# A change to a kernel

A Trainium2 kernel in raw Bass. Each change is traced through the code before it is run; then its result is given, and at the end why.

## The inputs

From the reference program:

~~~python
D_MODEL = 1024
BATCH = 1
SEQ = 128
DEPTH = 2
DEC_BATCH = 1
DEC_SEQ = 1024
PAST_LEN = 128
GRID_W = 64
N_BRANCH = 3
NA_HEADS = 8
NA_HEAD_DIM = 64
NA_WIDTH = NA_HEADS * NA_HEAD_DIM
NA_WIN_ROWS = 8
NA_WIN_COLS = 16
FNET_GROUPS = 4
FNET_GROUP_DIM = 128
FNET_WIDTH = FNET_GROUPS * FNET_GROUP_DIM
DIFF_HEADS = 4
DIFF_QK_DIM = 64
DIFF_V_DIM = 2 * DIFF_QK_DIM
DIFF_WIDTH = DIFF_HEADS * DIFF_V_DIM
BRANCH_WIDTH = 512
IN_WIDTH = 4 * NA_WIDTH + 2 * FNET_WIDTH + 4 * DIFF_WIDTH + N_BRANCH * D_MODEL
ROPE_BASE = 10000.0
EPS = 1e-6
Q_BLOCK = 128
NEG_INF = -1e30
kernel_name = "hybrid_diffusion_na_fnet_diffattn_step"
F32 = jnp.float32
_drawn_inputs = setup_inputs
def setup_inputs(seed: int = 0) -> dict:
    key = jax.random.key(seed)
    ks = jax.random.split(key, 24)
    n = jax.random.normal
    D = D_MODEL
    return {
        "x_prompt": n(ks[0], (BATCH, SEQ, D), F32),
        "x_sample": n(ks[1], (DEC_BATCH, DEC_SEQ, D), F32),
        "cache_na_k": n(ks[2], (DEC_BATCH, DEPTH, NA_HEADS, PAST_LEN, NA_HEAD_DIM), F32),
        "cache_na_v": n(ks[3], (DEC_BATCH, DEPTH, NA_HEADS, PAST_LEN, NA_HEAD_DIM), F32),
        "cache_diff_k": n(ks[4], (DEC_BATCH, DEPTH, DIFF_HEADS, PAST_LEN, 2 * DIFF_QK_DIM), F32),
        "cache_diff_v": n(ks[5], (DEC_BATCH, DEPTH, DIFF_HEADS, PAST_LEN, DIFF_V_DIM), F32),
        "c": n(ks[6], (DEC_BATCH, D), F32),
        "c_ctx": n(ks[7], (D,), F32),
        "norm_g": 1.0 + 0.02 * n(ks[8], (DEPTH, D), F32),
        "w_mod": 0.5 * D ** -0.5 * n(ks[9], (DEPTH, D, 3 * D), F32),
        "b_mod": 0.01 * n(ks[10], (DEPTH, 3 * D), F32),
        "w_in": D ** -0.5 * n(ks[11], (DEPTH, D, IN_WIDTH), F32),
        "na_rpb": 0.1 * n(ks[12], (DEPTH, NA_HEADS, 2 * NA_WIN_ROWS - 1, 2 * NA_WIN_COLS - 1), F32),
        "fnet_w": FNET_WIDTH ** -0.5 * n(ks[13], (DEPTH, FNET_WIDTH, FNET_WIDTH), F32),
        "diff_lq1": 0.1 * n(ks[14], (DEPTH, DIFF_QK_DIM), F32),
        "diff_lk1": 0.1 * n(ks[15], (DEPTH, DIFF_QK_DIM), F32),
        "diff_lq2": 0.1 * n(ks[16], (DEPTH, DIFF_QK_DIM), F32),
        "diff_lk2": 0.1 * n(ks[17], (DEPTH, DIFF_QK_DIM), F32),
        "diff_subln_g": 1.0 + 0.02 * n(ks[18], (DEPTH, DIFF_V_DIM), F32),
        "w_branch": BRANCH_WIDTH ** -0.5 * n(ks[19], (DEPTH, N_BRANCH, BRANCH_WIDTH, D), F32),
        "w_out": D ** -0.5 * n(ks[20], (DEPTH, D, D), F32),
        "final_g": 1.0 + 0.02 * n(ks[21], (D,), F32),
    }
def setup_inputs(seed=0):
    import zlib
    import numpy as np
    out = dict(_drawn_inputs(seed))
    spreads = {}
    factors = {'cache_na_k': 6.031,
     'cache_na_v': 5.075,
     'cache_diff_k': 4.796,
     'cache_diff_v': 4.496,
     'norm_g': 2.93,
     'b_mod': 4.14,
     'na_rpb': 39.32,
     'diff_lq1': 4.379,
     'diff_lk1': 5.297,
     'diff_lq2': 4.386,
     'diff_lk2': 6.101,
     'diff_subln_g': 8.0,
     'final_g': 7.519}
    for name, (base, spread) in spreads.items():
        noise = np.random.default_rng([zlib.crc32(name.encode()), seed]).standard_normal(out[name].shape)
        drawn = base * np.exp(spread * noise) if base else spread * noise
        out[name] = jnp.asarray(drawn.astype(out[name].dtype))
    for name, factor in factors.items():
        out[name] = (out[name] * factor).astype(out[name].dtype)
    return out
~~~

## The kernel

This version passes the check below. Parts that the changes do not touch are left out, as marked.

~~~python
import math
from collections import namedtuple
import numpy as np
import concourse.bass as bass
from concourse import mybir
F32 = mybir.dt.float32
F32R = mybir.dt.float32r
ALU = mybir.AluOpType
ACT = mybir.ActivationFunctionType
AX = mybir.AxisListType
P = 128
DEPTH = 2
D = 1024
KT = D // P
TL = 1024
TC = 128
T = TL + TC
TILES = T // P
LT = TL // P
CH = 384
NC = T // CH
PAST = 128
GW = 64
FIN_GROUPS = ((0, 2), (2, 6), (6, TILES))
WIN = 8
HEADS = 4
BW = 512
BK = BW // P
EPS = 1e-6
MODS = 3 * KT
# ... lines 31 to 40 stand in the diff
    at = {"na": (0, 2, 4, 6), "df": (11, 14, 16, 18)}[ph][p]
    out = []
    for kind in kinds:
        if kind == "g":
            out.append(("g", l, "", at))
            at += 1
        else:
            out.append((kind, l, ph, p + 1))
    return out
def plan():
    out = []
    for l in range(DEPTH):
        for ph in ("na", "fn", "df"):
            if ph == "fn":
                out += [(r, l, ph, m) for r in "uzw" for m in range(HEADS)]
                continue
            out += [(r, l, ph, 0) for r in "qkv"]
            for p in range(HEADS):
                out += [("z", l, ph, p)] + fillers(l, ph, p)
        out += [("b", l, "", i) for i in range(3 * KT)]
        out += [("o", l, "", m) for m in range(KT)]
    return out
def in_units(c):
    return c[0] in "qkvg" or (c[0] == "z" and c[2] != "fn")
STREAM = plan()
CHUNK = {c: i for i, c in enumerate(STREAM)}
SPLIT = STREAM
SPLIT_NO = {c: i for i, c in enumerate(SPLIT)}
JOBS = [c for c in SPLIT if not in_units(c) and c[0] != "o"]
JOB_NO = {c: i for i, c in enumerate(JOBS)}
# ... lines 71 to 73 left out
JOB_BEFORE = {c: next((x for x in JOBS[i - 1::-1] if bank_group(x) == bank_group(c)), None) if i else None
              for i, c in enumerate(JOBS)}
UNIT_JOBS = [c for c in SPLIT if in_units(c)]
UNIT_NO = {c: i for i, c in enumerate(UNIT_JOBS)}
PLAIN_NO = {c: i for i, c in enumerate(c for c in UNIT_JOBS if c[0] != "z")}
ZGATE_NO = {c: i for i, c in enumerate(c for c in UNIT_JOBS if c[0] == "z")}
def gate_no(c):
    return c[1] * 3 * KT + c[3]
def na_steps(l, p):
    units = [(c, n) for c in fillers(l, "na", p) for n in range(NC)]
    more, steps = len(units) - TILES, []
    for t in range(TILES):
        steps.append([units.pop(0) for _ in range(2 if t < more else 1)])
# ... lines 87 to 89 left out
def df_steps(l, h):
# ... lines 91 to 93 left out
    for t in range(TILES):
        steps.append([units.pop(0) for _ in range(2 if t in two else 1)])
    return steps
def df_banks(h, y, x):
    units, turned, out = [y, x, y, x], [], []
    for t, of in enumerate(df_steps(0, h)[1:]):
        two, pv = len(of) > 1, t % 2 or t == LT
        units += [x, y][:len(of)]
        turned.append(y)
        out.append(x if two else y)
# ... lines 104 to 112 left out
def unit_banks():
    banks, before = {}, {}
    for l in range(DEPTH):
        for ph in ("na", "df"):
            order = [((r, l, ph, 0), n, 3 * i + n if i < 2 else (6, 7, 0)[n]) for i, r in enumerate("qkv") for n in range(NC)]
            for p in range(HEADS):
                z = ("z", l, ph, p)
                if ph == "na":
                    order += [(z, n, 2 + n % 2) for n in range(NC)]
                    order += [(c, n, 2 + (i + 1) % 2) for i, (c, n) in enumerate(sum(na_steps(l, p), []))]
# ... lines 123 to 148 left out
def build(nc, x_in, cache_na_k, cache_na_v, cache_diff_k, cache_diff_v, cvec, norm_g, w_mod,
          b_mod, w_in, rpb, fnet_w, lams, subln_g, w_branch, w_out, final_g, rope, dft_c, dft_x, dft_t,
          y_out, new_na_k, new_na_v, new_diff_k, new_diff_v, xs_dram, outs_dram, gates_dram):
    base = (nc.sbuf_base + 31) // 32 * 32
    TB = T * 4
    TILE_B = P * 4
# ... lines 155 to 162 left out
    keep = Place(base)
    hhi = keep("hhi", [P, KT, T], F32R)
    hlo = keep("hlo", [P, KT, T], F32R)
    wraw = keep("wraw", [P, 2, KT, P])
    whi = keep("whi", [P, 2, KT, P], F32R)
    wlo = keep("wlo", [P, 2, KT, P], F32R)
    ident = keep("ident", [P, P])
    ones = keep("ones", [P, P])
    eps = keep("eps", [P, 1])
    gcol = keep("gcol", [P, DEPTH, KT])
    fgcol = keep("fgcol", [P, KT])
    bcol = keep("bcol", [P, DEPTH, MODS])
    subg = keep("subg", [P, DEPTH])
    modr = keep("modr", [P, MODS, 2])
    mul_a = keep("mul_a", [P, KT, 2])
    mul_g = keep("mul_g", [P, KT, 2])
    neglam = keep("neglam", [P, DEPTH])
    lprod = keep("lprod", [P, DEPTH, 2])
    lexp = keep("lexp", [P, DEPTH, 2])
    cth = keep("cth", [P, KT, 2])
    craw = keep("craw", [P, KT, 2])
    y0 = keep.at
    arena0 = y0 + KT * TB
    TK = T + PAST
    pl = Place(arena0)
    xT = pl("xT", [P, KT, T])
    ysum = nc.alloc_sbuf_tensor_at("ysum", [P, KT, T], F32, offset=arena0)
    sq = pl("sq", [P, 2, T])
    rstd = pl("rstd", [P, T])
    tn = pl("tn", [P, 2, T])
    mrow = pl("mrow", [P, 2, MOD_GROUP * P])
    assert pl.at <= nc.sbuf_usable_end
    wmod0 = [nc.alloc_sbuf_tensor_at(f"wmod{i}", [P, MOD_GROUP, KT, P], F32, offset=a)
             for i, a in enumerate((y0, y0 + KT * MOD_GROUP * TILE_B, base + KT // 2 * TB, base + (KT + KT // 2) * TB))]
    pl = Place(y0)
    raw_at = pl.at
    qraw = pl("qraw", [P, T])
    kraw = pl("kraw", [P, TK])
    vT = pl("vT", [P, T])
    high_at = pl.at
    qh = pl("qh", [P, T], F32R)
    ql = pl("ql", [P, T], F32R)
    kh = pl("kh", [P, TK], F32R)
    kl = pl("kl", [P, TK], F32R)
    vhi = pl("vhi", [P, TILES + 1, P], F32R)
    vlo = pl("vlo", [P, TILES + 1, P], F32R)
    vraw = pl("vraw", [P, P])
    gst_at = pl.at
    gst = pl("gst", [P, T])
    zs_at = pl.at
    zs = pl("zs", [P, T])
    obuf = pl("obuf", [P, T])
    stat = pl("stat", [P, 2, 8])
    na_at = pl.at
    gst2 = pl("gst2", [P, T])
    bias_free = pl.at
    bias = pl("bias", [P, 2, 2, BIAS_W])
    mraw = pl("mraw", [P, KT, P])
    sn = pl("sn", [P, 2, 4 * P])
    pth = pl("pth", [P, 2, 4, 2, P], F32R)
    ptl = pl("ptl", [P, 2, 4, 2, P], F32R)
    csilp = pl("csilp", [P, KT, 32])
    mrow4 = pl("mrow4", [P, P])
    fold4 = pl("fold4", [P, 2])
# ... lines 227 to 248 left out
    tab_t.append(pl("tab_t3", [P, 4, HK + 2]))
    tab_x = pl("tab_x", [P, 2, P])
    uT = pl("uT", [P, 2, T])
    fout = nc.alloc_sbuf_tensor_at("fout", [P, 2, T], F32, offset=pl.at - 2 * TB)
    f_tiles = [high_at + k * TB for k in range(6)] + [pl.at, pl.at + TB]
    low = Place(high_at + 6 * TB)
# ... lines 255 to 257 left out
    pl.at += 2 * TB
    ft = pl("ft", [P, T])
    xcs.append(pl("xcs1", [P, 2, P]))
# ... lines 261 to 269 left out
    def branch_tiles(name, first):
        return [nc.alloc_sbuf_tensor_at(f"{name}{k}", [P, T], F32R, offset=a) for k, a in enumerate(first)]
    fhi, flo = branch_tiles("fhi", f_tiles[:HEADS]), branch_tiles("flo", f_tiles[HEADS:])
    omh = [branch_tiles("omh0", (high_at, high_at + 2 * TB, base, base + TB)),
           branch_tiles("omh1", [base + (4 + k) * TB for k in range(BK)]),
           branch_tiles("omh2", [y0 + k * TB for k in range(BK)])]
    oml = [branch_tiles("oml0", (high_at + TB, high_at + 3 * TB, base + 2 * TB, base + 3 * TB)),
           branch_tiles("oml1", [base + (8 + k) * TB for k in range(BK)]),
           branch_tiles("oml2", [y0 + (BK + k) * TB for k in range(BK)])]
    pl = Place(arena0 + KT * TB)
# ... lines 280 to 287 left out
    res_at = [y0 + i * 2 * KT * TILE_B for i in range(4)] + [arena0 + KT * TB + i * 2 * KT * TILE_B for i in range(2)]
    wres_hi = [nc.alloc_sbuf_tensor_at(f"wres_hi{i}", [P, KT, P], F32R, offset=a) for i, a in enumerate(res_at)]
    wres_lo = [nc.alloc_sbuf_tensor_at(f"wres_lo{i}", [P, KT, P], F32R, offset=a + KT * TILE_B) for i, a in enumerate(res_at)]
# ... lines 291 to 295 left out
    early = [nc.alloc_sbuf_tensor_at(f"early{k}", [P, T], F32, offset=a)
             for k, a in enumerate((raw_at, raw_at + TB, raw_at + 2 * TB, zs_at))]
    def branch_raw(i):
        return early[i][:] if i < BK else oraw[:, i % 2, :]
    lamraw = nc.alloc_sbuf_tensor_at("lamraw", [P, DEPTH, 4, 64], F32, offset=y0 + 2 * KT * MOD_GROUP * TILE_B)
    lammul = nc.alloc_sbuf_tensor_at("lammul", [P, DEPTH, 2, 64], F32, offset=y0 + 2 * KT * MOD_GROUP * TILE_B + DEPTH * 4 * 64 * 4)
    ps = nc.alloc_psum_tensor("ps", [P, 8, 512], F32)
# ... lines 303 to 307 left out
    names = """setup_load m_load0 m_load1 m_load2 m_load3 x_in0 x_in1 x_in2 x_in3 mrow_done mrow_copied mod_folded mod_added ones_ready setup_done sq_paired sq_summed w_load0 w_load1 w_hi w_lo w_used
# ... lines 309 to 315 left out
    S = namedtuple("Semaphores", names)(*[nc.alloc_semaphore(n) for n in names])
    w_load, o_load, x_load = (S.w_load0, S.w_load1), (S.o_load0, S.o_load1), (S.x_load0, S.x_load1, S.x_load2, S.x_load3)
    m_load = (S.m_load0, S.m_load1, S.m_load2, S.m_load3)
# ... lines 319 to 359 left out
    with nc.Block() as block:
        @block.sync
        def _(sp):
# ... lines 363 to 387 left out
                if kind == "g":
                    sp.wait_ge(*unit_evac(c, NC - 1))
                    src = na_gates[p % 2] if p < GATES_NA else gst
                    sp.dma_start(gates_dram[p], src[:]).then_inc(S.g_store, 16)
                if kind in "kv":
                    out = {"na": (new_na_k, new_na_v), "df": (new_diff_k, new_diff_v)}[ph]["kv".index(kind)]
                    src = kraw[:, TL + PAST:] if kind == "k" else vT[:, TL:]
                    sp.wait_ge(*unit_evac(c, NC - 1))
                    sp.dma_start(out[l, p], src).then_inc(S.k_store, 16)
            def mod_to(n_end):
                while mods[0] < n_end:
                    i = mods[0]
                    if i:
                        sp.wait_ge(S.mr_used, i)
                    sp.dma_start(mraw[:], w_mod[late_mod(i)]).then_inc(S.mr_load, 16)
                    mods[0] += 1
            def cached(l, ph, p, n):
                ck, cv = {"na": (cache_na_k, cache_na_v), "df": (cache_diff_k, cache_diff_v)}[ph]
                if p:
                    sp.wait_ge(S.x_split, 2 * n)
                sp.dma_start(kraw[:, TL:TL + PAST], ck[l, p]).then_inc(S.kc_load, 16)
                if p:
                    sp.wait_ge(S.vc_lo, n)
                sp.dma_start(vraw[:], cv[l, p]).then_inc(S.vc_load, 16)
            for out, src in ((craw[:], cvec), (gcol[:], norm_g), (bcol[:], b_mod), (subg[:], subln_g), (fgcol[:], final_g)):
                sp.dma_start(out, src).then_inc(S.setup_load, 16)
            sp.dma_start(lamraw[:], lams.rearrange("(o a) b c -> o a b c", o=1).broadcast_to([P, DEPTH, 4, 64])
# ... lines 415 to 423 stand in the diff
                weights_to(CHUNK["q", l, "na", 0] + 3)
                if l:
                    sp.wait_ge(S.store, 16 * NC)
                sp.wait_ge(S.h_ready, KT + l * NC * KT)
                cached(l, "na", 0, 2 * HEADS * l)
                sp.dma_start(bias[:, 0], rpb[l, 0]).then_inc(S.bias_load, 16)
                for r in "qkv":
                    keep_streaming((r, l, "na", 0))
                for p in range(HEADS):
                    n, u = 2 * HEADS * l + p, l * HEADS + p
                    weights_to(CHUNK["z", l, "na", p] + 3)
                    if p + 1 < HEADS:
                        cached(l, "na", p + 1, n + 1)
                        if p:
                            sp.wait_ge(S.na_b, u * 2 * TILES)
                        sp.dma_start(bias[:, (p + 1) % 2], rpb[l, p + 1]).then_inc(S.bias_load, 16)
                    for j, c in enumerate(fillers(l, "na", p)):
                        weights_to(CHUNK[c] + 3)
                        if l + 1 < DEPTH:
                            mod_to(MOD_STEPS * p + (3, 4, 6, 7, 8)[j])
                        keep_streaming(c)
                        if p == HEADS - 1 and j == 0:
                            sp.wait_ge(S.x_split, 2 * (n + 1))
                            sp.wait_ge(S.v_done, 3 * (n + 1))
                            sp.wait_ge(S.vc_lo, n + 1)
                            sp.wait_ge(S.k_store, 32 * (n + 1))
                            sp.wait_ge(S.na_b, u * 2 * TILES)
# ... lines 451 to 498 left out
                def result(n, half):
                    ms = slice(half * KT // 2, (half + 1) * KT // 2)
# ... lines 501 to 549 left out
        def _(pe):
            mm = nc.tensor.matmul
            def job(c, mhi, mlo, rows_ready=None, between={}):
                s, at, kt = SPLIT_NO[c], 3 * bank_group(c), chunk_k(c)
                mhi, mlo = ([of[k] if c[0] in "bw" else of[:, k, :] for k in range(kt)] for of in (mhi, mlo))
# ... lines 555 to 568 left out
            def unit(c, n, k0=0, k1=KT):
                s, bank = SPLIT_NO[c], BANK[c, n]
                if k0 == 0:
# ... lines 572 to 575 left out
                for k in range(k0, k1):
# ... lines 577 to 579 left out
                if k1 == KT:
                    x.then_inc(unit_done(c, n)[0], 1)
            def first_units(l, k0=0, k1=KT):
                cs = [("q", l, "na", 0), ("k", l, "na", 0)]
                if k0 == 0:
                    for c in cs:
                        pe.wait_ge(S.w_lo, SPLIT_NO[c] + 1)
                for k, c in [(k, c) for k in range(k0, min(k1, QK_TOGETHER)) for c in cs] + [
                        (k, c) for c in cs for k in range(max(k0, QK_TOGETHER), k1)]:
                    pe.wait_ge(S.h_ready, KT * l + k + 1)
                    for s in (SPLIT_NO[c],):
                        for a, b in ((whi, hhi), (whi, hlo), (wlo, hhi)):
                            for n in range(NC):
                                x = mm(ps[:, BANK[c, n], 0:CH], a[:, s % 2, k, :], b[:, k, n * CH:(n + 1) * CH],
                                       start=(k == 0 and a is whi and b is hhi), stop=(k == KT - 1 and a is wlo))
                                if k == KT - 1 and a is wlo:
                                    x.then_inc(unit_done(c, n)[0], 1)
            def transposed(bank, srcs):
                for j, src in enumerate(srcs):
                    x = nc.tensor.transpose(ps[:, bank, j * P:(j + 1) * P], src, ident[:])
                return x
            def values_to_rows(n, v, i, bank):
                pe.wait_ge(*unit_evac(v, (1, 2, 2)[i]))
                transposed(bank, [vT[:, t * P:(t + 1) * P] for t in range(4 * i, min(4 * i + 4, TILES))]
                           ).then_inc(S.v_done, 1)
            def score(outs, t, k0, k1):
                for i, (a, b) in enumerate(((qh, kh), (qh, kl), (ql, kh))):
                    for e, out in outs:
                        r = slice(64 * e, 64 * e + 64)
                        x = mm(out, a[r, t * P:(t + 1) * P], b[r, k0:k1], start=(i == 0), stop=(i == 2))
                return x
            def modulation(i):
                pe.wait_ge(S.mr_load, 16 * (i + 1))
                if i:
                    pe.wait_ge(S.mr_added, i)
                for k in range(KT):
                    r = slice(32 * (k % 4), 32 * (k % 4) + 32)
                    x = mm(ps[r, 5, 0:P], csilp[:, k, :], mraw[:, k, :], start=(k < 4), stop=(k >= 4))
                x.then_inc(S.mr_used, 1)
            def modulation_sums(i):
# ... lines 620 to 626 stand in the diff
                    r = slice(32 * (k % 4), 32 * (k % 4) + 32)
                    x = mm(ps[r, 6 + i % 2, :].rearrange("p (c n) -> p c n", n=P), csilp[:, k, :], wmod0[i][:, :, k, :],
                           start=(k < 4), stop=(k >= 4))
                x.then_inc(S.mrow_done, 1)
            def first_modulation_sums(i):
                pe.wait_ge(S.mrow_copied, i + 1)
                for j in range(MOD_GROUP):
                    x = mm(ps[:, 6 + i % 2, 2 * j:2 * j + 2], mrow[:, i % 2, j * P:(j + 1) * P], fold4[:], start=True, stop=True)
                x.then_inc(S.mod_folded, 1)
            def sum_squares(l, n):
                pe.wait_ge(S.sq_added, (l * NC + n + 1) * (KT - 1))
                mm(ps[:, 5, 0:CH], ones[:], csqs[:], start=True, stop=True).then_inc(S.ss_done, 1)
            def out_unit(l, n, m, k0=0, k1=KT):
                s, bank, i = SPLIT_NO["o", l, "", m], 6 + m % 2, out_no(l, n, m)
                if k0 == 0:
                    if n == 0:
                        pe.wait_ge(S.w_lo, s + 1)
                    if n or m >= 2:
                        pe.wait_ge(S.out_evac, i - 1)
                hi, lo = halves(s)
                for k in range(k0, k1):
                    if n == 0 and m < 2:
                        pe.wait_ge(S.y_lo, KT * l + k + 1)
                    for a, b in ((hi, hhi), (hi, hlo), (lo, hhi)):
                        x = mm(ps[:, bank, 0:CH], a[:, k, :], b[:, k, n * CH:(n + 1) * CH],
                               start=(k == 0 and a is hi and b is hhi), stop=(k == KT - 1 and a is lo))
                if k1 == KT:
                    x.then_inc(out_unit_done(l, n, m)[0], 1)
            pe.wait_ge(S.ones_ready, 1)
            for i in range(KT // 2):
                pe.wait_ge(S.sq_paired, i + 1)
                for n in range(NC):
# ... lines 659 to 674 stand in the diff
                    pe.wait_ge(S.h_ready, KT + KT)
                    unit(q, 0, 0, 5)
                    sum_squares(l - 1, NC - 1)
                    unit(q, 0, 5, KT)
                    pe.wait_ge(S.h_ready, KT + 2 * KT)
                    unit(q, 1)
                    unit(k, 0)
                    unit(k, 1)
                    pe.wait_ge(S.rstd_ready, 1 + NC * l)
                    for i, c in [(i, c) for i in range(QK_TOGETHER) for c in (q, k)] + [
                            (i, c) for c in (q, k) for i in range(QK_TOGETHER, KT)]:
                        pe.wait_ge(S.h_ready, KT + 2 * KT + i + 1)
                        unit(c, 2, i, i + 1)
                for i in range(NC):
                    unit(("v", l, "na", 0), i)
                for p in range(HEADS):
                    n, u = 2 * HEADS * l + p, l * HEADS + p
                    u0 = u * 2 * TILES
                    z, v = ("z", l, "na", p), ("v", l, "na", p)
                    def scores(t):
                        if t:
                            pe.wait_ge(S.na_b, u0 + 2 * t)
                        if t == LT:
                            x = score([(e, ps[:, e, 0:P]) for e in range(2)], t, TL + PAST, TK)
                        elif t == LT - 1:
                            x = score([(e, ps[:, e, 0:3 * P]) for e in range(2)], t, TL - 2 * P, TL + PAST)
                        else:
                            k0, k1 = na_tiles(t)[0] * P, (t + 2) * P
                            score([(e, ps[:, e, 0:k1 - k0]) for e in range(2)], t, k0, k1)
                            x = score([(e, ps[:, e, k1 - k0:k1 - k0 + PAST]) for e in range(2)], t, TL, TL + PAST)
# ... lines 705 to 712 left out
                    def values(t):
# ... lines 714 to 717 left out
                        for j, vtile in enumerate(tiles):
# ... lines 719 to 736 left out
                    for t, units in enumerate(na_steps(l, p)):
# ... lines 738 to 750 left out
                def pair(g, j):
# ... lines 752 to 759 left out
                    for i, t in enumerate((j, j + 4) if j < 4 else (8,)):
# ... lines 761 to 765 left out
                def over_tokens(g):
                    n = l * HEADS + g
                    pe.wait_ge(S.folded, n * 5 + 4)
                    for i, bank in enumerate((3, 4, 5, 6)):
# ... lines 770 to 783 left out
                if l + 1 < DEPTH:
                    pe.wait_ge(S.mr_added, LATE_MODS)
# ... lines 786 to 815 left out
                for h in range(HEADS):
# ... lines 817 to 820 left out
                    def scores(t):
# ... lines 822 to 825 left out
                        else:
                            for b, (k0, k1) in enumerate(((0, 512), (512, 1024), (1024, 1152))):
                                x = score([(m, ps[:, 3 * m + b, 0:k1 - k0]) for m in range(2)], t, k0, k1)
                        x.then_inc(S.df_s, 2)
                    def probs_t(t, g):
# ... lines 831 to 835 left out
                        for j, kt in enumerate(tiles):
                            x = nc.tensor.transpose(ps[:, DF_TURN_BANK[h][t], j * P:(j + 1) * P], e1[:, t % 2, kt * P:(kt + 1) * P], ident[:])
                        x.then_inc(S.df_pt, 1)
                    def values(pair):
                        w = 2 * P if pair < 4 else P
                        tiles = [*range(LT), TILES] if pair < 4 else [LT]
                        for j, vtile in enumerate(tiles):
# ... lines 843 to 864 left out
                    for t, units in enumerate(steps[1:]):
# ... lines 866 to 909 left out
        def _(act):
# ... lines 911 to 927 left out
            def evacuate(c, n):
                kind, l, ph, p = c
                src, cols = ps[:, BANK[c, n], 0:CH], slice(n * CH, (n + 1) * CH)
# ... lines 931 to 990 left out
            def chunk_norms(l, n):
                u = l * NC + n
                act.wait_ge(S.ss_done, 2 + u)
                if n:
                    act.wait_ge(*((S.y_ready, n * KT) if l else (S.h_ready, KT + n * KT)))
                fn(crstd[:], ps[:, 5, 0:CH], ACT.Ln, bias=eps[:, 0:1], scale=1.0 / D)
                act.drain()
                fn(crstd[:], crstd[:], ACT.Exp, scale=-0.5).then_inc(S.rstd_ready, 1)
            def chunk_high(n, m):
                i = n * KT + m
                act.wait_ge(S.t_ready, KT + i + 1)
                act.wait_ge(*out_unit_done(0, n, KT - 1))
                for a, b, j in parts(n):
                    x = fn(hhi[:, m, n * CH + a:n * CH + b], ctn[:, i % 2, a:b], ACT.Identity, bias=modr[:, m, j:j + 1])
                x.then_inc(S.hi_ready, 1)
            act.wait_ge(S.setup_load, 16 * 6)
            fn(cth[:], craw[:], ACT.Tanh, scale=0.5).then_inc(S.cth_ready, 1)
            act.wait_ge(S.lprod_ready, 1)
            fn(lexp[:], lprod[:], ACT.Exp).then_inc(S.cth_ready, 1)
            for m in range(KT):
                squares(m)
            def token_norms():
                act.wait_ge(S.ss_done, 1)
                fn(by_chunk(rstd[:]), group(0), ACT.Ln, bias=eps[:, 0:1], scale=1.0 / D)
                act.drain()
                fn(rstd[:], rstd[:], ACT.Exp, scale=-0.5).then_inc(S.rstd_ready, 1)
            def modulation_copy(i):
                act.wait_ge(S.mrow_done, i + 1)
                if i >= 2:
                    act.wait_ge(S.mod_folded, i - 1)
# ... lines 1021 to 1028 stand in the diff
                    for m in range(KT):
                        chunk_high(NC - 1, m)
                        if m in (3, 4):
                            evacuate(("q", l, "na", 0), m - 3)
                        if m in (6, 7):
                            evacuate(("k", l, "na", 0), m - 6)
# ... lines 1035 to 1043 stand in the diff
                        x.then_inc(S.hi_ready, 1)
                for r in "qk":
                    for i in range(NC - 1 if l else 0, NC):
                        evacuate((r, l, "na", 0), i)
                act.drain()
                query_high()
                key_high(2 * HEADS * l)
                for i in range(NC):
                    evacuate(("v", l, "na", 0), i)
                for p in range(HEADS):
                    n, u = 2 * HEADS * l + p, l * HEADS + p
                    u0 = u * 2 * TILES
                    z = ("z", l, "na", p)
                    def exps(t, e):
                        nk = P * len(na_tiles(t))
                        act.wait_ge(S.na_b, u0 + 2 * t + e + 1)
                        fn(sn[:, e, 0:nk], sn[:, e, 0:nk], ACT.Exp, bias=stat[:, e, 1:2],
                           accum_out=stat[:, e, 3:4]).then_inc(S.na_e, 1)
                    def highs(t, e):
                        n = len(na_tiles(t))
                        act.wait_ge(S.na_pt, u0 + 2 * t + e + 1)
                        if e == 0 and t >= 2:
                            act.wait_ge(S.na_pv, TILES * u + t - 1)
                        fn(pth[:, t % 2, 0:n, e, :], ps[:, 6 + e, 0:n * P].rearrange("p (t n) -> p t n", n=P), ACT.Copy
                           ).then_inc(S.na_pth, 1)
                    if p:
                        act.wait_ge(S.na_pv, TILES * u)
                    cached_high(n)
# ... lines 1072 to 1081 left out
                    for t, units in enumerate(na_steps(l, p)):
# ... lines 1083 to 1097 left out
                def forward(g):
                    u_in = projected("u", l, "fn", g)
                    grid = uT[:, g % 2, 0:TL].rearrange("p (r c) -> p c r", c=GW)
                    for i, (a, b) in enumerate(((0, 24), (24, 48), (48, GW))):
# ... lines 1102 to 1109 left out
                def over_tokens(g):
# ... lines 1111 to 1121 left out
                    act.drain()
# ... lines 1123 to 1156 left out
                def head_norm(u):
# ... lines 1158 to 1161 left out
                    act.drain()
# ... lines 1163 to 1172 left out
                for h in range(HEADS):
# ... lines 1174 to 1213 left out
                    for t, units in enumerate(steps[1:]):
# ... lines 1215 to 1265 left out
        def _(dve):
# ... lines 1267 to 1272 left out
            dve.drain()
            v.tensor_reduce(lprod[:], lammul[:], AX.X, ALU.add).then_inc(S.lprod_ready, 1)
            dve.wait_ge(S.cth_ready, 2)
            v.scalar_tensor_tensor(out=cth[:], in0=cth[:], scalar=1.0, in1=craw[:], op0=ALU.add, op1=ALU.mult)
            v.tensor_tensor(neglam[:], lexp[:, :, 1], lexp[:, :, 0], ALU.subtract)
            dve.drain()
            v.tensor_scalar(csilp[:, :, 0:2], cth[:], 0.5, None, ALU.mult)
            dve.wait_ge(S.setup_done, 1)
            v.tensor_tensor(fold4[:], ident[:, 0:2], ident[:, 32:34], ALU.add)
            dve.drain()
            for j in (64, 96):
                x = v.tensor_tensor(fold4[:], fold4[:], ident[:, j:j + 2], ALU.add)
                dve.drain()
            x.then_inc(S.csilp_ready, 1)
            for l in range(DEPTH):
                lam_init = 0.8 - 0.6 * math.exp(-0.3 * l)
                v.tensor_scalar(neglam[:, l:l + 1], neglam[:, l:l + 1], -lam_init, None, ALU.add)
                v.tensor_scalar(subg[:, l:l + 1], subg[:, l:l + 1], 1.0 - lam_init, None, ALU.mult)
            def scale_factors(l, k0, k1):
                for j in range(2):
                    x = v.scalar_tensor_tensor(out=mul_a[:, k0:k1, j], in0=modr[:, KT + k0:KT + k1, j], scalar=1.0,
                                               in1=gcol[:, l, k0:k1], op0=ALU.add, op1=ALU.mult)
                return x
            def chunk_scaled(n, m):
                i = n * KT + m
                for a, b, j in parts(n):
                    x = v.scalar_tensor_tensor(out=ctn[:, i % 2, a:b], in0=xT[:, m, n * CH + a:n * CH + b],
                                               scalar=mul_a[:, m, j:j + 1], in1=crstd[:, a:b], op0=ALU.mult, op1=ALU.mult)
                x.then_inc(S.t_ready, 1)
            def chunk_input(n, m):
                i = n * KT + m
                dve.drain()
                if m == 0:
                    dve.wait_ge(S.rstd_ready, 2 + n)
                    chunk_scaled(n, 0)
                if m + 1 < KT:
                    chunk_scaled(n, m + 1)
                dve.wait_ge(S.hi_ready, KT + i + 1)
                for a, b, j in parts(n):
                    x = v.scalar_tensor_tensor(out=hlo[:, m, n * CH + a:n * CH + b], in0=ctn[:, i % 2, a:b],
                                               scalar=modr[:, m, j:j + 1], in1=hhi[:, m, n * CH + a:n * CH + b].bitcast(F32),
                                               op0=ALU.add, op1=ALU.subtract)
                x.then_inc(S.h_ready, 1)
            def chunk_result(n, m):
                if m == 0:
                    dve.drain()
                    dve.wait_ge(S.rstd_ready, 2 + NC + n)
                x = xT[:, m, n * CH:(n + 1) * CH]
                v.scalar_tensor_tensor(out=x, in0=x, scalar=fgcol[:, m:m + 1], in1=crstd[:], op0=ALU.mult, op1=ALU.mult
                                       ).then_inc(S.y_ready, 1)
            def gate_factors():
# ... lines 1324 to 1339 stand in the diff
                        x = v.scalar_tensor_tensor(out=tn[:, m % 2, a:b], in0=xT[:, m, a:b], scalar=mul_a[:, m, j:j + 1],
                                                   in1=rstd[:, a:b], op0=ALU.mult, op1=ALU.mult)
                    x.then_inc(S.t_ready, 1)
                def h_low(m):
                    dve.wait_ge(S.hi_ready, m + 1)
                    for j, (a, b) in enumerate(((0, TL), (TL, T))):
                        x = v.scalar_tensor_tensor(out=hlo[:, m, a:b], in0=tn[:, m % 2, a:b], scalar=modr[:, m, j:j + 1],
                                                   in1=hhi[:, m, a:b].bitcast(F32), op0=ALU.add, op1=ALU.subtract)
# ... lines 1348 to 1355 stand in the diff
                    gate_factors()
# ... lines 1357 to 1372 stand in the diff
                    _, _, ph, p = c
                    to = (df_zs[p % 2] if ph == "df" else zs)[:, n * CH:(n + 1) * CH]
                    dve.wait_ge(S.z_tanh, NC * ZGATE_NO[c] + n + 1)
                    v.scalar_tensor_tensor(out=to, in0=to, scalar=1.0, in1=ps[:, BANK[c, n], 0:CH],
                                           op0=ALU.add, op1=ALU.mult).then_inc(S.z_evac, 1)
                def value_low(n, i, bank):
                    a, b = 4 * i, min(4 * i + 4, TILES)
                    dve.wait_ge(S.v_hi, 3 * n + i + 1)
                    v.tensor_tensor(vlo[:, a:b, :], ps[:, bank, 0:(b - a) * P].rearrange("p (t n) -> p t n", n=P),
                                    vhi[:, a:b, :].bitcast(F32), ALU.subtract).then_inc(S.v_lo, 1)
                for p in range(HEADS):
                    n, u = 2 * HEADS * l + p, l * HEADS + p
                    u0 = u * 2 * TILES
                    z = ("z", l, "na", p)
                    def biased(t, e):
                        nk, at = P * len(na_tiles(t)), bias_at(t)
                        dve.wait_ge(S.na_s, u0 + 2 * t + e + 1)
                        if t:
                            dve.wait_ge(S.na_pt, u0 + 2 * (t - 1) + e + 1)
                        v.tensor_tensor_reduce(out=sn[:, e, 0:nk], in0=ps[:, e, 0:nk], in1=bias[:, p % 2, e, at:at + nk], scale=1.0,
                                               scalar=-3.0e38, op0=ALU.add, op1=ALU.max, accum_out=stat[:, e, 0:1])
                        dve.drain()
                        v.tensor_scalar(stat[:, e, 1:2], stat[:, e, 0:1], -1.0, None, ALU.mult).then_inc(S.na_b, 1)
                    def normed(t, e):
                        st = stat[:, e]
                        nk = P * len(na_tiles(t))
                        dve.wait_ge(S.na_e, u0 + 2 * t + e + 1)
                        v.reciprocal(st[:, 4:5], st[:, 3:4])
                        dve.drain()
# ... lines 1402 to 1408 left out
                    def gated(t):
# ... lines 1410 to 1412 left out
                        for e in range(2):
                            r = slice(64 * e, 64 * e + 64)
# ... lines 1415 to 1428 left out
                    for t in range(TILES):
# ... lines 1430 to 1436 left out
                        if l + 1 < DEPTH and t < MOD_STEPS:
                            i = MOD_STEPS * p + t
                            dve.wait_ge(S.mr_done, i + 1)
                            of, at = late_mod(i)
                            if i == KT:
                                gate_factors()
                            v.tensor_scalar(modr[:, at, :], ps[:, 5, P:P + 2], bcol[:, of, at:at + 1], None, ALU.add
                                            ).then_inc(S.mr_added, 1)
                        gated(t)
                def folds(g):
                    n = l * HEADS + g
                    for j in range(4):
# ... lines 1449 to 1451 left out
                        v.tensor_tensor(xsum[:, j].rearrange("p a b -> p (a b)"), lo, hi, ALU.add)
# ... lines 1453 to 1456 left out
                def over_tokens(g):
# ... lines 1458 to 1460 left out
                    for i in range(2):
# ... lines 1462 to 1466 left out
                        v.tensor_tensor(ft[:, TL - 2 * first - i:TL // 2:-2], ps[:, bank, first:HK],
                                        qsb[:, i, first:HK], ALU.add).then_inc(S.q_done, 1)
                def fn_gate(m):
                    dve.wait_ge(S.th_ready, l * HEADS + m + 1)
                    v.scalar_tensor_tensor(out=by_chunk(fzs[m][:]), in0=by_chunk(fzs[m][:]), scalar=1.0,
                                           in1=group(bank_group(("z", l, "fn", m))), op0=ALU.add, op1=ALU.mult
# ... lines 1473 to 1494 left out
                def gated_head(u):
                    dve.drain()
                    v.tensor_tensor(obuf[:], obuf[:], df_zs[u % 2][:], ALU.mult).then_inc(S.out_ready, 1)
                def rotated(x, part):
                    dve.drain()
# ... lines 1500 to 1505 left out
                    else:
                        v.tensor_tensor(x[:, 0:TL], xc[:, 0:TL], xr[:, 0:TL], ALU.add).then_inc(S.rope_done, 1)
# ... lines 1508 to 1512 left out
                for h in range(HEADS):
# ... lines 1514 to 1521 left out
                    def scaled_e2(t):
# ... lines 1523 to 1526 left out
                        dve.drain()
                        v.tensor_scalar(e2[:, 0:nk], e2[:, 0:nk], st[:, 5:6], neglam[:, l:l + 1], ALU.mult, ALU.mult)
                    def combined(t):
                        st = stat[:, t % 2]
                        nk = TC if t == LT else TL + PAST
                        dve.drain()
                        v.scalar_tensor_tensor(out=e1[:, t % 2, 0:nk], in0=e1[:, t % 2, 0:nk], scalar=st[:, 4:5],
                                               in1=e2[:, 0:nk], op0=ALU.mult, op1=ALU.add).then_inc(S.df_p, 1)
                    def lows(t, g):
                        dve.wait_ge(S.df_pth, u * (3 * LT + 1) + 3 * t + g + 1)
                        w = min(4, TILES - 4 * g) if t < LT else 1
                        at = (slice(None), slice(4 * g, 4 * g + w), slice((t % 2) * P, (t % 2 + 1) * P))
# ... lines 1539 to 1561 left out
                    turns = {1: "q0", 2: "q1", 3: "q2", 4: "q3 k0", 5: "k1", 6: "k2", 7: "k3"} if h + 1 < HEADS else {}
# ... lines 1563 to 1587 left out
                for i in range(3 * KT):
# ... lines 1589 to 1599 left out
                    v.scalar_tensor_tensor(out=by_chunk(out), in0=by_chunk(gth[:, i % 3, :]), scalar=1.0,
                                           in1=group(bank_group(("b", l, "", i))), op0=ALU.add, op1=ALU.mult
                                           ).then_inc(S.dve_evac, 1)
                    if b:
                        dve.drain()
                        v.tensor_tensor(ysum[:, m, :], ysum[:, m, :], out, ALU.add).then_inc(S.y_added, 1)
# ... lines 1606 to 1613 left out
                if l + 1 < DEPTH:
                    scale_factors(l + 1, 0, KT)
                for n in range(NC):
                    for m in range(KT):
# ... lines 1618 to 1620 left out
                        for a, b, j in parts(n):
                            x = v.scalar_tensor_tensor(out=xT[:, m, n * CH + a:n * CH + b], in0=ps[:, 6 + m % 2, a:b],
                                                       scalar=mul_g[:, m, j:j + 1], in1=xold[:, i % 4, a:b],
                                                       op0=ALU.mult, op1=ALU.add)
# ... lines 1625 to 1631 left out
        def _(pool):
# ... lines 1633 to 1643 left out
            def add_squares(l, n, m):
# ... lines 1645 to 1647 left out
                g_.tensor_tensor(csqs[:], csqs[:], csq[:, m % 2, :], ALU.add).then_inc(S.sq_added, 1)
            g_.memset(ident[:], 0.0)
            pool.drain()
            g_.affine_select(out=ident[:], in_=ident[:], compare_op=ALU.not_equal, fill=1.0, base=0,
# ... lines 1652 to 1731 left out
def window_tables(na_rpb):
# ... lines 1733 to 1735 left out
    for t in (0, 1, LT - 1):
# ... lines 1737 to 1741 left out
        at = slice(bias_at(t), bias_at(t) + len(tiles) * P)
# ... lines 1743 to 1753 left out
def heads_rows(a, of):
    return np.ascontiguousarray(a.reshape(1, DEPTH, HEADS * of, P // of, TC).transpose(0, 1, 2, 4, 3))
def kernel(x_prompt, x_sample, cache_na_k, cache_na_v, cache_diff_k, cache_diff_v, c, c_ctx, norm_g, w_mod, b_mod,
# ... lines 1757 to 1762 left out
    ins = {
# ... lines 1764 to 1768 left out
        "w_mod": by_chunks(arr(w_mod)), "b_mod": arr(b_mod).reshape(DEPTH, MODS, P).transpose(2, 0, 1), "w_in": by_chunks(arr(w_in)),
# ... lines 1770 to 1780 left out
    args = [nc.dram_tensor(n, a.shape, F32, kind="ExternalInput").ap() for n, a in ins.items()]
    args += [nc.dram_tensor(n, s, F32, kind="ExternalOutput").ap() for n, s in outs.items()]
    args.append(nc.dram_tensor("xs_dram", (NC, KT, P, CH), F32, kind="Internal").ap())
    args.append(nc.dram_tensor("outs_dram", (3, BK, P, T), F32, kind="Internal").ap())
    args.append(nc.dram_tensor("gates_dram", (3 * KT, P, T), F32, kind="Internal").ap())
# ... lines 1786 to 1792 left out
~~~

## The check

Each version is built for the chip and then run in the instruction-level simulator with its race detector on. The run must end, and the outputs must be finite and agree with the reference within bounds. A version can fail by a data race, a semaphore race, a deadlock, NaN or inf, wrong values, a read of memory that it has not written, or a refusal by the build. The simulator fills memory that was never written with NaN and refuses most reads of bytes that still belong to an earlier tile.

## Change 1, to the kernel above

~~~diff
--- before.py
+++ after.py
@@ -31,10 +31,11 @@
 ROUTE = {"z": "dve", "u": "act", "w": "dve", "b": "dve"}
 MOD_GROUP = 4
 QK_TOGETHER = 5
+FIRST_BLOCKS = ((0, 1), (1, 3), (3, 5), (5, 8))
 RES_AHEAD = 3
 BEHIND = {2: (0,), 3: (1,), 4: (2,), 5: (3, 4), 6: (5,), 7: (6, 7)}
-MOD_ORDER = (0, 2, 1, 3)
-LATE_MODS = MODS - len(MOD_ORDER) * MOD_GROUP + MODS
+FIRST_MODS = [(2 * i, 2 * i + 1, KT + 2 * i, KT + 2 * i + 1) for i in range(KT // 2)]
+LATE_MODS = MODS - 2 * KT + MODS
 MOD_STEPS = LATE_MODS // HEADS
 def fillers(l, ph, p):
     kinds = {"na": ("qkgvg", "qkgvg", "qkgvg", "ggggg"), "df": ("qgkgvg", "qkgvg", "qkgvg", "gggggg")}[ph][p]
@@ -415,9 +416,10 @@
                          ).then_inc(S.setup_load, 16)
             for i, arrived in enumerate(x_arrived):
                 sp.dma_start(xT[:, 2 * i:2 * i + 2, :], x_in[2 * i:2 * i + 2].rearrange("k p t -> p k t")).then_inc(arrived, 16)
-            for i, g in enumerate(MOD_ORDER):
-                sp.dma_start(wmod0[i][:], w_mod[0, g * MOD_GROUP:(g + 1) * MOD_GROUP].rearrange("c p k n -> p c k n")
-                             ).then_inc(m_load[i], 16)
+            for i, of in enumerate(FIRST_MODS):
+                for j in (0, 2):
+                    sp.dma_start(wmod0[i][:, j:j + 2], w_mod[0, of[j]:of[j] + 2].rearrange("c p k n -> p c k n")
+                                 ).then_inc(m_load[i], 16)
                 if i == 0:
                     weights_to(2)
             for l in range(DEPTH):
@@ -620,7 +622,7 @@
                 pe.wait_ge(S.mr_copied, i + 1)
                 mm(ps[:, 5, P:P + 2], mrow4[:], fold4[:], start=True, stop=True).then_inc(S.mr_done, 1)
             def first_modulation(i):
-                pe.wait_ge(m_load[i], 16)
+                pe.wait_ge(m_load[i], 32)
                 if i >= 2:
                     pe.wait_ge(S.mod_added, i - 1)
                 for k in range(KT):
@@ -659,16 +661,10 @@
                     x = mm(ps[:, n, 0:CH], ones[:], (sq, tn)[i % 2][:, 0, n * CH:(n + 1) * CH], start=(i == 0), stop=(i == KT // 2 - 1))
                 x.then_inc(S.sq_summed if i < KT // 2 - 1 else S.ss_done, 1)
             pe.wait_ge(S.csilp_ready, 1)
-            first_modulation(0)
-            first_modulation(1)
-            first_modulation_sums(0)
-            first_modulation_sums(1)
-            first_units(0, 0, 2)
-            first_modulation(2)
-            first_modulation(3)
-            first_modulation_sums(2)
-            first_modulation_sums(3)
-            first_units(0, 2, KT)
+            for i, (k0, k1) in enumerate(FIRST_BLOCKS):
+                first_modulation(i)
+                first_modulation_sums(i)
+                first_units(0, k0, k1)
             for l in range(DEPTH):
                 if l:
                     q, k = ("q", l, "na", 0), ("k", l, "na", 0)
@@ -1021,8 +1017,6 @@
                 fn(mrow[:, i % 2, :], ps[:, 6 + i % 2, :], ACT.Copy).then_inc(S.mrow_copied, 1)
             split_to(2)
             token_norms()
-            modulation_copy(0)
-            modulation_copy(1)
             for l in range(DEPTH):
                 if l:
                     chunk_norms(l - 1, NC - 1)
@@ -1035,9 +1029,8 @@
                     act.wait_ge(S.store, 16 * NC)
                 else:
                     for m in range(KT):
-                        if m == KT // 2:
-                            modulation_copy(2)
-                            modulation_copy(3)
+                        if m % 2 == 0:
+                            modulation_copy(m // 2)
                         act.wait_ge(S.t_ready, m + 1)
                         for j, (a, b) in enumerate(((0, TL), (TL, T))):
                             x = fn(hhi[:, m, a:b], tn[:, m % 2, a:b], ACT.Identity, bias=modr[:, m, j:j + 1])
@@ -1324,16 +1317,18 @@
                 return v.tensor_scalar(mul_g[:], modr[:, 2 * KT:, :], 0.25, None, ALU.mult)
             def first_modulation(i):
                 dve.wait_ge(S.mod_folded, i + 1)
-                at = slice(MOD_ORDER[i] * MOD_GROUP, (MOD_ORDER[i] + 1) * MOD_GROUP)
-                for j in range(2):
-                    x = v.tensor_tensor(modr[:, at, j], ps[:, 6 + i % 2, j:2 * MOD_GROUP:2], bcol[:, 0, at], ALU.add)
+                for c in (0, 2):
+                    at = slice(FIRST_MODS[i][c], FIRST_MODS[i][c] + 2)
+                    for j in range(2):
+                        x = v.tensor_tensor(modr[:, at, j], ps[:, 6 + i % 2, 2 * c + j:2 * c + 4:2], bcol[:, 0, at], ALU.add)
                 x.then_inc(S.mod_added, 1)
+                dve.drain()
+                scale_factors(0, 2 * i, 2 * i + 2)
             for i in range(KT // 2):
                 dve.wait_ge(S.sq_ready, 2 * i + 2)
                 pair = (sq, tn)[i % 2]
                 v.tensor_tensor(pair[:, 0, :], pair[:, 0, :], pair[:, 1, :], ALU.add).then_inc(S.sq_paired, 1)
             first_modulation(0)
-            first_modulation(1)
             for l in range(DEPTH):
                 def scaled(m):
                     for j, (a, b) in enumerate(((0, TL), (TL, T))):
@@ -1348,8 +1343,6 @@
                     x.then_inc(S.h_ready, 1)
                 if l == 0:
                     dve.drain()
-                    scale_factors(0, 0, KT // 2)
-                    dve.drain()
                     dve.wait_ge(S.rstd_ready, 1)
                     scaled(0)
                 else:
@@ -1357,16 +1350,13 @@
                     for i in range(KT):
                         chunk_input(NC - 1, i)
                 for m in range(0 if l else KT):
-                    late = m + 1 == KT // 2
+                    late = m % 2 and m + 1 < KT
                     if m + 1 < KT and not late:
                         dve.drain()
                         scaled(m + 1)
                     h_low(m)
                     if late:
-                        first_modulation(2)
-                        first_modulation(3)
-                        dve.drain()
-                        scale_factors(0, KT // 2, KT)
+                        first_modulation((m + 1) // 2)
                         dve.drain()
                         scaled(m + 1)
                 def silu_unit(c, n):
~~~

### Trace

1. The hunks in order.
   - Constants: `FIRST_BLOCKS` is new, `FIRST_MODS` replaces `MOD_ORDER`, and `LATE_MODS` is rewritten.
   - SP: each `wmod0[i]` is filled by two DMAs of two chunks each, both on `m_load[i]`.
   - PE `first_modulation`: the wait rises from 16 to 32.
   - PE main order: modulation i, its sums, then a block of `first_units`, for i = 0..3 (banks 6, 7 and 0 to 5; `mrow_copied`, `mod_folded`, `h_ready`).
   - ACT: the two early `modulation_copy` calls go, and copy m//2 now runs at every even m.
   - DVE `first_modulation`: two slices of two rows into `modr`, then a drain and `scale_factors(0, 2i, 2i+2)`. Only call 0 is made early.
   - DVE loop: the old `scale_factors` calls go, `late` holds for odd m below 7, and it calls `first_modulation((m + 1) // 2)`.

2. Constants. `KT` and `MODS` stand above line 31, so the names resolve. `FIRST_MODS` is (0,1,8,9), (2,3,10,11), (4,5,12,13), (6,7,14,15). That covers 0..15, as the old groups did. `LATE_MODS` was 24 - 16 + 24 = 32 and is 24 - 16 + 24 = 32 now. `late_mod` itself is left out, but the count it serves has not moved.

3. Loads. For i = 1 the two DMAs read `w_mod[0, 2:4]` and `w_mod[0, 10:12]` into `wmod0[1][:, 0:2]` and `[:, 2:4]`. Both add 16 to `m_load[1]`. Can the wait for 32 be met early? Two DMAs in flight on one semaphore make intermediate values ambiguous, but 32 is the full total of both, and the only printed wait asks for it. Both have landed when it passes.

4. Columns. The sums put chunk j in columns 2j and 2j+1. On DVE, c=0, j=1 reads `ps[..., 1:4:2]`, which is columns 1 and 3. With c=2, j=0 it reads `4:8:2`, which is 4 and 6. Each has two elements, matching `modr[:, at, j]` and `bcol[:, 0, at]`. For i=3, c=2, `at` is 14:16, and `scale_factors(0, 6, 8)` reads `modr` rows 14 and 15. The `dve.drain()` stands between the write and that read. The second drain before `scaled(m + 1)`, or the one under `if l == 0`, covers `mul_a`. The indexing is right.

5. Does the new order deadlock?
   - First trip: PE modulation 0, ACT copy 0, PE sums 0, DVE modulation 0, `scaled(0)`, ACT `hhi[0]`, DVE `h_low(0)`, giving `h_ready` 1. PE block (0,1) needs exactly 1.
   - PE then issues modulation 1. ACT copy 1 comes at m=2, after `hhi[1]`, whose `t_ready` 2 comes from `scaled(1)` at DVE m=0. DVE m=1 does `h_low(1)`, then waits for `mod_folded` 2, which PE delivers.
   - Middle: block (1,3) needs `h_ready` 3. DVE at m=2 does `scaled(3)` and `h_low(2)`, giving 3. Modulation 2 follows, and DVE m=3 waits for `mod_folded` 3 after `h_low(3)`.
   - Last: block (3,5) needs `h_ready` 5, from `h_low(4)` at m=4. PE then does modulation 3, ACT copies at m=6, and DVE m=5 waits for `mod_folded` 4. At m=7 `late` is false.
   
   No cycle appears.

6. PSUM reuse. Modulation 2 writes bank 6 after `mod_added` 1, and modulation 3 writes bank 7 after `mod_added` 2. Those are the DVE reads of the previous tenants. `mrow[:, i % 2]` is rewritten after `mod_folded` reaches i-1. Could a modulation's start flag disturb the open q and k groups? `first_mm` clears only the written bank, and by the `BANK` formula 3*i + n, q and k hold 0 to 5. Banks 6 and 7 are apart. `first_units` marks start only at k=0 and stop only at k=7, so splitting it into four blocks changes no flag. Block (5,8) gives k = 5..7 for q and then for k.

7. What lies under the modulation weights? Their addresses are `(y0, y0 + KT * MOD_GROUP * TILE_B, base + KT // 2 * TB, base + (KT + KT // 2) * TB)`, and these are not touched by the diff. `hhi` starts at `base`, 8 × 4608 bytes, and `hlo` at `base + 8 * TB`. Each `wmod0` takes 4 × 8 × 512 = 16384 bytes. So `wmod0[2]` lies on `hhi[4..7]`, starting at `hhi[4]`, and `wmod0[3]` on `hlo[4..7]`, starting exactly at `hlo[:, 4, :]` and reaching into `hlo[7]`.

8. `wmod0[2]`: is it read before `hhi[4]` is written? ACT at m=4 first calls `modulation_copy(2)`, which waits for `mrow_done` 3, the end of PE modulation 2. Only then does it write `hhi[:, 4]`. This one closes, and the DMA is covered through PE's `m_load[2]` wait.

9. `wmod0[3]`: is it read before `hlo[4]` is written? DVE at m=4 runs `h_low(4)`, whose only wait is `hi_ready` 5. ACT gives that after copy 2, long before `mrow_done` 4. On PE, `first_modulation(3)` follows `first_units(0, 3, 5)`, which waits for `h_ready` 5, the increment of that very `h_low(4)`. So on every schedule `hlo[4]` is written before PE reads `wmod0[3]`, and the first chunk's weights are partly replaced by activation residues.

10. Is anything in that overlap also unordered? There are at least two cases.
    - DMA against DVE: the SP loads of `wmod0[3]` signal `m_load[3]`, and the printed waiter is PE's `wait_ge(m_load[i], 32)` in modulation 3, after `h_ready` 5. No chain from `m_load[3]` reaches DVE before `h_low(4)`. The DMA write and the DVE write to the same bytes have no order.
    - PE against DVE: at m=5, `h_low(5)` needs only `hi_ready` 6. ACT writes `hhi[5]` after `t_ready` 6, from `scaled(5)` at DVE m=4. None of that waits for modulation 3. PE reads `wmod0[3]` over `hlo[5]` while DVE may write it.
    
    In the old order both late modulations stood before `first_units(0, 2, KT)`, and ACT's `modulation_copy(3)` stood before `hhi[4]`, so `hi_ready` 5 carried the protection. The removed block took that edge away.

11. Other overlays. `wmod0[0]` and `wmod0[1]` lie from `y0`, under `qraw` and its neighbours. Those are written by evacuations after the last k of q and k, later on PE than both modulations. `lamraw` at `y0` + 32768 is unchanged.

12. Weighing. Arithmetic, counts, banks and deadlock all hold. The overlap of `wmod0[3]` with `hlo[4..7]` does not. It gives overwritten weights in modulation 3 on every schedule, hence wrong shift and scale for chunks 6 and 7. Before that result reaches an output, the accesses of step 10 are unordered, which a race detector meets first, at `h_low(4)` or `h_low(5)`. The forecast is a data race, with wrong values as the runner-up.

Verdict before the run: it fails with a data race (chance of passing: 4 in 100).

### Result

The version failed with a data race.

~~~text
RaceCondition: Single-core race (core 0)
WRITE(hlo_50) without proper synchronization with prior op WRITE(wmod3_78) that updates m_load3 to 16, but this WRITE only waited on m_load3 >= 0. The prior op is SDMA packets on HWDGE queue of SP (qSPDynamicHW) engines 0,1,2,3,4,5,6,7,8,9,10,11,12,13,14,15 (#18 on engine 0).
Prior Instruction I-208 :  SP DMACopy out=[dt.float32@wmod3_78_set:[[4096, 128], [1024, 2], [1, 1024]]] in=[dt.float32@w_mod_set+786432:[[1024, 128], [131072, 2], [1, 1024]]] queue=qSPDynamicHW mode=Copy oob_is_err=True cce_op=AluOpType.bypass single_packet=False ant_dge_precooked=True  update:S[m_load3]+=16
Current Instruction I-24965 : DVE TensorScalarPtr wait:S[hi_ready]>=5 out=[dt.float32r@hlo_50_set+4608:[[9216, 128], [1, 1024]]] in=[dt.float32@tn_73_set:[[2304, 128], [1, 1024]], dt.float32@modr_61_set+8:[[48, 128], [1, 1]], dt.float32@hhi_49_set+4608:[[9216, 128], [1, 1024]]] op0=AluOpType.add reverse0=False op1=AluOpType.subtract reverse1=False apply_transpose=False is_tensor_scalar_addr=False is_scalar_tensor_tensor=True is_tensor_tensor_scan=False negate_second_output=False 
~~~

## Trying a fix

Steps 9 and 10 found this fault: SP's DMA into `wmod3` adds 16 to `m_load3`, while DVE writes `hlo` at offset 4608, chunk 4, after only `hi_ready>=5`. A repair must end modulation 3 on PE before that count, as the removed `modulation_copy(3)` placement did.

~~~diff
--- before.py
+++ after.py
@@ -32,5 +32,5 @@
 MOD_GROUP = 4
 QK_TOGETHER = 5
-FIRST_BLOCKS = ((0, 1), (1, 3), (3, 5), (5, 8))
+FIRST_BLOCKS = ((0, 1), (1, 3), (3, 4), (4, 8))
 RES_AHEAD = 3
 BEHIND = {2: (0,), 3: (1,), 4: (2,), 5: (3, 4), 6: (5,), 7: (6, 7)}
@@ -1030,6 +1030,6 @@
                 else:
                     for m in range(KT):
-                        if m % 2 == 0:
-                            modulation_copy(m // 2)
+                        for i in {0: (0,), 2: (1,), 4: (2, 3)}.get(m, ()):
+                            modulation_copy(i)
                         act.wait_ge(S.t_ready, m + 1)
                         for j, (a, b) in enumerate(((0, TL), (TL, T))):
~~~

ACT now waits for `mrow_done` 4 before `hhi[4]`, so `hi_ready` 5 orders every `hlo[4..7]` write after PE's reads and both loads. The new risk is a deadlock: PE reaches modulation 3 after block (3,4), which needs only `h_ready` 4, and ACT and DVE supply that before ACT's copy 3. Bank 7 and `mrow` keep their guards. Splitting at k=4 keeps all flags. A fault in left-out lines remains possible, but a pass is likely. Chance of passing: 91 in 100.

The patched version passed the check.

The run confirms that the patched order ends without a race or deadlock and with values in bounds; it was not run on a chip. The patch cures the fault. It gives up block (3,5): chunk 4's products, and the write of `hhi[4]`, now follow modulation 3. Neither hunk was tested alone. "A repair must end modulation 3 on PE before that count" is too strong: a place for `wmod0[3]` clear of live data would also do.

## Why change 1 failed

The rule, from the code and the message: a write over a DMA's destination must be ordered after that DMA's completion, here by a chain from its semaphore, and after the last read of the loaded data. Before the change, ACT ran `modulation_copy(3)` before `hhi[4]`. That copy needed `mrow_done` 4 and hence `m_load[3]`, so `hi_ready` 5 carried both orders.

A chip would be harmed, by the code alone: if the DMA lands first, PE reads residues as weights; if it lands last, `hlo[4]` holds weights. Not run.

The trace in hindsight. The forecast was right. Step 10's first case names the reported pair, built on step 7's addresses and step 9's order.

Step 9, "the first chunk's weights are partly replaced", and step 12, "overwritten weights in modulation 3 on every schedule", are false: if the DMA lands last, `hlo[4]` is spoiled and those weights survive. If it lands first, 4608 bytes cover the whole first chunk (4096) and 512 of the second.

Step 12, "wrong shift and scale for chunks 6 and 7", is false: `h_low(4)` reaches shifts 6 and 7. Scale 6 is hit only if `h_low(5)` precedes the read. Scale 7 starts at byte 12288, beyond 9216.

Step 11, "Those are written by evacuations", is not true of all of them: SP's `cached` loads `kraw[:, TL:TL + PAST]`, which lies under `wmod0[0]`. Its conclusion stands, since that load follows `wait_ge(S.h_ready, KT + l * NC * KT)`, which at l = 0 comes after all four first modulations have read their weights.

The result settles the DMA order. The PE against DVE case of step 10 went unreported, and the patched version orders it too, since `hi_ready` 5 now follows `mrow_done` 4.

To carry over. When a change moves a producer stage later, find every buffer overlaid on that stage's inputs and check that its new writer still waits, through some chain, for the load and the last read of the old contents.
